# Mix phase pipelined two units earlier, with its tail work respread across engines, and a per-group first top-k in routing

A Trainium2 kernel in raw Bass, reviewed for correctness before it was run.

## The reference

~~~python
import math
import jax, jax.numpy as jnp
from jax import lax
import numpy as np
D_MODEL = 1024
BATCH = 1
SEQ = 1024
DEPTH = 1
HEAD_DIM = 64
FOX_HEADS = 8
SWA_HEADS = 8
SWA_KV_HEADS = 2
SWA_GROUP = SWA_HEADS // SWA_KV_HEADS
FOX_W = FOX_HEADS * HEAD_DIM
SWA_QW = SWA_HEADS * HEAD_DIM
SWA_KVW = SWA_KV_HEADS * HEAD_DIM
MIX_WIDTH = FOX_W + SWA_QW
WINDOW = 128
Q_BLOCK = 128
ROPE_THETA = 10000.0
OFF_FQ = 0
OFF_FK = OFF_FQ + FOX_W
OFF_FV = OFF_FK + FOX_W
OFF_FF = OFF_FV + FOX_W
OFF_SQ = OFF_FF + FOX_HEADS
OFF_SK = OFF_SQ + SWA_QW
OFF_SV = OFF_SK + SWA_KVW
IN_COLS = OFF_SV + SWA_KVW
PEER_HEADS = 8
N_KEYS = 128
N_EXPERTS = N_KEYS * N_KEYS
PEER_DKEY = 256
PEER_HALF = PEER_DKEY // 2
PEER_TOPK = 16
PEER_TOK_BLOCK = 128
LN_EPS = 1e-5
ALPHA = (2.0 * DEPTH) ** 0.25
BETA = (8.0 * DEPTH) ** -0.25
kernel_name = "hymba_fox_swa_sink_peer_deepnorm"
def layer_norm(x, g, b):
    xf = x.astype(jnp.float32)
    mu = jnp.mean(xf, axis=-1, keepdims=True)
    var = jnp.mean(jnp.square(xf - mu), axis=-1, keepdims=True)
    return ((xf - mu) * lax.rsqrt(var + LN_EPS) * g.astype(jnp.float32) + b.astype(jnp.float32)).astype(x.dtype)
def rope(x, pos):
    half = HEAD_DIM // 2
    inv = ROPE_THETA ** (-jnp.arange(half, dtype=jnp.float32) / half)
    ang = pos.astype(jnp.float32)[:, None] * inv[None, :]
    cos = jnp.cos(ang)[None, :, None, :]
    sin = jnp.sin(ang)[None, :, None, :]
    xf = x.astype(jnp.float32)
    x1, x2 = xf[..., :half], xf[..., half:]
    return jnp.concatenate([x1 * cos - x2 * sin, x2 * cos + x1 * sin], axis=-1).astype(x.dtype)
def forgetting_attention(q, k, v, f_logit):
    B, S, H, D = q.shape
    c = jnp.cumsum(jax.nn.log_sigmoid(f_logit.astype(jnp.float32)), axis=1)
    c = jnp.transpose(c, (0, 2, 1))
    scale = D ** -0.5
    outs = []
    for i in range(S // Q_BLOCK):
        q0, q1 = i * Q_BLOCK, (i + 1) * Q_BLOCK
        s = jnp.einsum('bqhd,bkhd->bhqk', q[:, q0:q1], k[:, :q1],
                       preferred_element_type=jnp.float32) * scale
        bias = c[:, :, q0:q1, None] - c[:, :, None, :q1]
        causal = (q0 + jnp.arange(Q_BLOCK))[:, None] >= jnp.arange(q1)[None, :]
        s = jnp.where(causal[None, None], s + bias, -jnp.inf)
        p = jax.nn.softmax(s, axis=-1)
        outs.append(jnp.einsum('bhqk,bkhd->bqhd', p.astype(v.dtype), v[:, :q1]))
    return jnp.concatenate(outs, axis=1)
def sliding_window_attention(q, k, v, sinks):
    B, S, H, D = q.shape
    nb = S // WINDOW
    scale = D ** -0.5
    qb = q.reshape(B, nb, WINDOW, SWA_KV_HEADS, SWA_GROUP, D)
    def banded(t):
        tb = t.reshape(B, nb, WINDOW, SWA_KV_HEADS, D)
        prev = jnp.pad(tb, ((0, 0), (1, 0), (0, 0), (0, 0), (0, 0)))[:, :-1]
        return jnp.concatenate([prev, tb], axis=2)
    kb, vb = banded(k), banded(v)
    s = jnp.einsum('bnqkgd,bnjkd->bnkgqj', qb, kb, preferred_element_type=jnp.float32) * scale
    r = jnp.arange(WINDOW)[:, None]
    j = jnp.arange(2 * WINDOW)[None, :]
    diff = r + WINDOW - j
    in_window = (diff >= 0) & (diff < WINDOW)
    key_pos = jnp.arange(nb)[:, None] * WINDOW - WINDOW + jnp.arange(2 * WINDOW)[None, :]
    mask = in_window[None] & (key_pos >= 0)[:, None, :]
    s = jnp.where(mask[None, :, None, None], s, -jnp.inf)
    sink = sinks.astype(jnp.float32).reshape(SWA_KV_HEADS, SWA_GROUP)[None, None, :, :, None, None]
    sink = jnp.broadcast_to(sink, s.shape[:-1] + (1,))
    p = jax.nn.softmax(jnp.concatenate([s, sink], axis=-1), axis=-1)[..., :-1]
    o = jnp.einsum('bnkgqj,bnjkd->bnqkgd', p.astype(v.dtype), vb)
    return o.reshape(B, S, H, D)
def peer_ffn(x, w_query, sub_keys, expert_u, expert_v):
    B, S, Dm = x.shape
    xt = x.reshape((B * S) // PEER_TOK_BLOCK, PEER_TOK_BLOCK, Dm)
    def block(xb):
        tb = xb.shape[0]
        q = (xb @ w_query).reshape(tb, PEER_HEADS, 2, PEER_HALF)
        s = jnp.einsum('thpc,hpnc->thpn', q, sub_keys, preferred_element_type=jnp.float32)
        top_s, top_i = lax.top_k(s, PEER_TOPK)
        cand_s = (top_s[:, :, 0, :, None] + top_s[:, :, 1, None, :]).reshape(tb, PEER_HEADS, PEER_TOPK * PEER_TOPK)
        cand_i = (top_i[:, :, 0, :, None] * N_KEYS + top_i[:, :, 1, None, :]).reshape(tb, PEER_HEADS, PEER_TOPK * PEER_TOPK)
        best_s, best_pos = lax.top_k(cand_s, PEER_TOPK)
        idx = jnp.take_along_axis(cand_i, best_pos, axis=-1)
        g = jax.nn.softmax(best_s, axis=-1)
        u = expert_u[idx]
        h = jax.nn.gelu(jnp.einsum('thkd,td->thk', u, xb, preferred_element_type=jnp.float32), approximate=False)
        w = (g * h).astype(xb.dtype)
        return jnp.einsum('thk,thkd->td', w, expert_v[idx])
    return lax.map(block, xt).reshape(B, S, Dm)
def setup_inputs(seed: int = 0) -> dict:
    key = jax.random.key(seed)
    ks = jax.random.split(key, 14)
    f32 = jnp.float32
    nrm = lambda k, shape: jax.random.normal(k, shape, dtype=f32)
    x = nrm(ks[0], (BATCH, SEQ, D_MODEL))
    w_in = nrm(ks[1], (DEPTH, D_MODEL, IN_COLS)) * D_MODEL ** -0.5
    b_forget = 0.1 * nrm(ks[2], (DEPTH, FOX_HEADS))
    swa_sinks = 0.1 * nrm(ks[3], (DEPTH, SWA_HEADS))
    w_out = nrm(ks[4], (DEPTH, MIX_WIDTH, D_MODEL)) * MIX_WIDTH ** -0.5 * BETA
    ln1_g = 1.0 + 0.01 * nrm(ks[5], (DEPTH, D_MODEL))
    ln1_b = 0.01 * nrm(ks[6], (DEPTH, D_MODEL))
    w_query = nrm(ks[7], (DEPTH, D_MODEL, PEER_HEADS * PEER_DKEY)) * D_MODEL ** -0.5
    sub_keys = nrm(ks[8], (DEPTH, PEER_HEADS, 2, N_KEYS, PEER_HALF)) * PEER_HALF ** -0.5
    expert_u = nrm(ks[9], (DEPTH, N_EXPERTS, D_MODEL)) * D_MODEL ** -0.5
    expert_v = nrm(ks[10], (DEPTH, N_EXPERTS, D_MODEL)) * BETA
    ln2_g = 1.0 + 0.01 * nrm(ks[11], (DEPTH, D_MODEL))
    ln2_b = 0.01 * nrm(ks[12], (DEPTH, D_MODEL))
    return {"x": x, "w_in": w_in, "b_forget": b_forget, "swa_sinks": swa_sinks, "w_out": w_out,
            "ln1_g": ln1_g, "ln1_b": ln1_b, "w_query": w_query, "sub_keys": sub_keys,
            "expert_u": expert_u, "expert_v": expert_v, "ln2_g": ln2_g, "ln2_b": ln2_b}
def reference(x, w_in, b_forget, swa_sinks, w_out, ln1_g, ln1_b, w_query, sub_keys,
              expert_u, expert_v, ln2_g, ln2_b):
    B, S, _ = x.shape
    pos = jnp.arange(S)
    for l in range(DEPTH):
        proj = x @ w_in[l]
        fq = proj[..., OFF_FQ:OFF_FK].reshape(B, S, FOX_HEADS, HEAD_DIM)
        fk = proj[..., OFF_FK:OFF_FV].reshape(B, S, FOX_HEADS, HEAD_DIM)
        fv = proj[..., OFF_FV:OFF_FF].reshape(B, S, FOX_HEADS, HEAD_DIM)
        ff = proj[..., OFF_FF:OFF_SQ] + b_forget[l]
        sq = rope(proj[..., OFF_SQ:OFF_SK].reshape(B, S, SWA_HEADS, HEAD_DIM), pos)
        sk = rope(proj[..., OFF_SK:OFF_SV].reshape(B, S, SWA_KV_HEADS, HEAD_DIM), pos)
        sv = proj[..., OFF_SV:IN_COLS].reshape(B, S, SWA_KV_HEADS, HEAD_DIM)
        fox_out = forgetting_attention(fq, fk, fv, ff).reshape(B, S, FOX_W)
        swa_out = sliding_window_attention(sq, sk, sv, swa_sinks[l]).reshape(B, S, SWA_QW)
        mix = jnp.concatenate([fox_out, swa_out], axis=-1) @ w_out[l]
        x = layer_norm(ALPHA * x + mix, ln1_g[l], ln1_b[l])
        ffn = peer_ffn(x, w_query[l], sub_keys[l], expert_u[l], expert_v[l])
        x = layer_norm(ALPHA * x + ffn, ln2_g[l], ln2_b[l])
    return x
_drawn_inputs = setup_inputs
def setup_inputs(seed=0):
    import zlib
    import numpy as np
    out = dict(_drawn_inputs(seed))
    spreads = {}
    factors = {'swa_sinks': 51.754, 'ln2_g': 32.004, 'ln2_b': 32.65}
    for name, (base, spread) in spreads.items():
        noise = np.random.default_rng([zlib.crc32(name.encode()), seed]).standard_normal(out[name].shape)
        drawn = base * np.exp(spread * noise) if base else spread * noise
        out[name] = __import__('jax').numpy.asarray(drawn.astype(out[name].dtype))
    for name, factor in factors.items():
        out[name] = (out[name] * factor).astype(out[name].dtype)
    return out
~~~

## The kernel before

This version passed the check below.

Parts that the change does not touch are left out, as marked.

~~~python
from contextlib import ExitStack
from dataclasses import dataclass
import numpy as np
import concourse.bass as bass
from concourse import mybir
P = 128
D_MODEL = 1024
SEQ = 1024
KD = D_MODEL // P
TILES = SEQ // P
HEAD_DIM = 64
FOX_HEADS = 8
SWA_HEADS = 8
PAIRS = FOX_HEADS // 2
N_KEYS = 128
PEER_HEADS = 8
TOPK = 16
SETS = 2 * PEER_HEADS
CHUNK = 32
GROUP = 4
GATHERED = 3
DENSE = TILES - GATHERED
TOKENS = DENSE * P
PAIRED = N_KEYS // GROUP // 2
TURNS = PAIRED // 2
SHARE = PEER_HEADS * TOPK // TURNS
PICKS = SHARE * GATHERED
TAKES = 2 * TURNS * PICKS
RING = 6
DOWN_TILES = [[t for t in range(DENSE) if min(t, GROUP - 1) == q] for q in range(GROUP)]
LN_EPS = 1e-5
ALPHA = 2.0 ** 0.25
SCALE = HEAD_DIM ** -0.5
LOW = -3.0e38
# ... lines 35 to 37 left out
ALU = mybir.AluOpType
ACT = mybir.ActivationFunctionType
AX = mybir.AxisListType
UNITS = 2 * TILES
PROBS = 4
FOX_CHUNKS = 6
SWA_CHUNKS = 4
FOX_SHARES = (4, 4, 4, 4, 4, 4, 3, 3, 2, 3, 3, 2, 2, 2, 2, 2)
FOX_PROJECTED = (1, 3, 5, 8, 11, 15)
LAST_FOX_SHARES = [(0, 0)] * UNITS
LAST_FOX_PROJECTED, LAST_FOX_TURNED, LAST_FOX_SECOND = {}, {}, {}
# ... lines 49 to 57 left out
OUT_CAST = 12
# ... lines 59 to 80 left out
def attention_phase(nc, x_t, w_fox, w_swa, w_skv, w_forget, b_forget, sinks, w_out, consts, mixed_t, wide, early,
                    x1_t, ident, iota, local):
    with ExitStack() as ctx:
        sb = lambda name, shape, dt=F32: ctx.enter_context(nc.sbuf_tensor("att_" + name, shape, dt))
        sem = lambda name: ctx.enter_context(nc.semaphore(name))
# ... lines 86 to 126 left out
        s_psum = [ctx.enter_context(nc.psum_tensor(f"s_psum{k}", [P, 2, 512], F32)) for k in range(2)]
        t_psum = [ctx.enter_context(nc.psum_tensor(f"t_psum{k}", [P, 512], F32)) for k in range(2)]
        o_psum = ctx.enter_context(nc.psum_tensor("a_o_psum", [P, 2, P], F32))
        p_psum = ctx.enter_context(nc.psum_tensor("p_psum", [P, 512], F32))
# ... lines 131 to 149 left out
        with nc.Block() as block:
# ... lines 151 to 196 left out
            def _(pe):
                def products(out, left, right, start, stop):
                    for a, b in ((0, 0), (0, 1), (1, 0)):
                        mm = pe.matmul(out, left(a), right(b), start=start and a + b == 0, stop=stop and a == 1)
                    return mm
                def project_fox(pair, kp, first, last):
                    for piece in range(first, last):
                        chunk, c = divmod(piece, KD)
# ... lines 205 to 218 left out
                        if c == KD - 1:
                            mm.then_inc(chunk_done, 1)
                def project_swa(pair, kp, first, last):
                    for piece in range(first, last):
                        chunk = min(piece // KD, 2) + (piece == 2 * KD + 1)
# ... lines 224 to 281 left out
                mm.then_inc(bcast_done, 1)
                def scores(pair, kp, qb):
                    u, length = 2 * qb, (qb + 1) * P
                    if qb == 0:
# ... lines 286 to 361 left out
            def _(dve):
                for c in range(KD):
                    dve.wait_ge(x_hi, c + 1)
                    dve.tensor_tensor(xt[:, 1, c], x_raw[:, c], xt[:, 0, c], ALU.subtract).then_inc(x_lo, 1)
                    if c == 0:
                        dve.wait_ge(w_hi, 2)
                        dve.tensor_tensor(w_f[:, 1], w_f_raw[:, :, :], w_f[:, 0], ALU.subtract).then_inc(w_lo, 1)
                        dve.tensor_tensor(w_kv[:, 1], w_kv_raw, w_kv[:, 0], ALU.subtract).then_inc(w_lo, 1)
                dve.wait_ge(const_in, 16 * 9)
                dve.tensor_copy(ident16[:, :], ident[:, :]).then_inc(const_made, 1)
# ... lines 372 to 382 left out
                dve.wait_ge(f_step, 4)
                dve.tensor_tensor(f_tmp[0], f_tmp[0], f_tmp[2], ALU.subtract).then_inc(f_step, 1)
                dve.wait_ge(f_step, 5)
                dve.wait_ge(const_made, 4)
# ... lines 387 to 412 left out
                def bias_and_max(pair, u):
# ... lines 414 to 425 left out
                    dve.tensor_reduce(neg_max[:, u % PROBS, 0:1], probs[:, u % PROBS, 0:length], AX.X, ALU.max,
                                      negate=True).then_inc(max_done, 1)
                def scale_out(pair, u):
                    qb, hh, n = u // 2, u % 2, UNITS * pair + u
# ... lines 430 to 465 left out
            def _(pool):
                for n in range(2 * PAIRS):
# ... lines 468 to 473 left out
                    else:
                        raw_w, split = w_raw[:, 0], w_sq[:, k]
                        if pair >= 2:
                            pool.wait_ge(chunk_done, FOX_CHUNKS * PAIRS + SWA_CHUNKS * (pair - 2) + 2)
                    pool.tensor_copy(split[:, 0], raw_w).then_inc(pair_hi, 1)
                    pool.wait_ge(pair_hi, n + 1)
                    pool.tensor_tensor(split[:, 1], raw_w, split[:, 0], ALU.subtract).then_inc(pair_lo, 1)
                for c in range(KD):
                    pool.wait_ge(w_o_hi, c + 1)
                    pool.tensor_tensor(xt[:, 1, c], w_o_raw[c], xt[:, 0, c], ALU.subtract).then_inc(w_o_lo, 1)
            @block.scalar
            def _(act):
# ... lines 486 to 573 left out
def mix_phase(nc, mixed_t, x_rows, ln1_g, ln1_b, w_query, sub_keys, x1_rows, x1_split, wide, early, x1_t, ident,
              keys, local, g_psum, q_done):
    units = TILES * PAIRS
    with ExitStack() as ctx:
        sb = lambda name, shape, dt=F32: ctx.enter_context(nc.sbuf_tensor("mx_" + name, shape, dt))
        sem = lambda name: ctx.enter_context(nc.semaphore("mx_" + name))
# ... lines 580 to 595 left out
        acc = [ctx.enter_context(nc.psum_tensor(f"mx_acc{k}", [P, D_MODEL], F32)) for k in range(2)]
        t_psum = ctx.enter_context(nc.psum_tensor("mx_t_psum", [P, 4 * P], F32))
        o_psum = ctx.enter_context(nc.psum_tensor("mx_o_psum", [P, 2, P], F32))
        ln_in, keys_in, sets_in = sem("ln_in"), sem("keys_in"), sem("sets_in")
        mixed_in = [sem(f"mixed_in{k}") for k in range(2)]
        rows_in = [sem(f"rows_in{k}") for k in range(2)]
# ... lines 602 to 606 left out
        moments_done, std_done, rstd_step = sem("moments_done"), sem("std_done"), sem("rstd_step")
        centred, x1_done, turned = sem("centred"), sem("x1_done"), sem("turned")
        x1_t_ready, hi_ready, lo_ready = sem("x1_t_ready"), sem("hi_ready"), sem("lo_ready")
        x1_stored = [sem(f"x1_stored{k}") for k in range(2)]
        split_stored = [sem(f"split_stored{k}") for k in range(2)]
        def window(n):
            t = n // PAIRS
            first = P * max(t - 1, 0)
            return t, n % PAIRS, first, (t + 1) * P - first
        NORM, TURN, STEPS = 2 * PAIRS, 3 * PAIRS - 1, units + PAIRS + 3
        with nc.Block() as block:
            @block.sync
            def _(sp):
                def load_mixed(t):
                    sp.dma_start(mixed[:, t % 2], mixed_t[t]).then_inc(mixed_in[t % 2], 16)
                def load_rows(t):
                    sp.dma_start(rows[:, t % 2], x_rows[t]).then_inc(rows_in[t % 2], 16)
                load_mixed(0)
                load_rows(0)
                sp.dma_start(ln_g[:, :], ln1_g.partition_broadcast(P)).then_inc(ln_in, 16)
                sp.dma_start(ln_b[:, :], ln1_b.partition_broadcast(P)).then_inc(ln_in, 16)
                load_mixed(1)
                load_rows(1)
                for t in range(TILES):
                    k = t % 2
                    if t + 2 < TILES:
                        sp.wait_ge(mix_done, t + 1)
                        load_mixed(t + 2)
                    sp.wait_ge(x1_done, t + 1)
                    sp.dma_start(x1_rows[t], rows[:, k]).then_inc(x1_stored[k], 16)
                    sp.dma_start(w_q[:, 2 * t:2 * t + 2], w_query[:, 2 * t:2 * t + 2]
                                 ).then_inc(sets_in if t < 4 else keys_in, 16)
                    if t + 2 < TILES:
                        sp.wait_ge(x1_stored[k], 16 * (t // 2 + 1))
                        sp.wait_ge(turned, t + 1)
                        load_rows(t + 2)
                    sp.wait_ge(lo_ready, t + 1)
                    sp.dma_start(x1_split[t], split[:, k]).then_inc(split_stored[k], 16)
                sp.dma_start(keys[:, :, :], sub_keys).then_inc(keys_in, 16)
                for k in range(2):
                    sp.wait_ge(x1_stored[k], 16 * (TILES // 2))
                    sp.wait_ge(split_stored[k], 16 * (TILES // 2))
                sp.wait_ge(keys_in, 16 * (TILES - 4 + 1))
            @block.tensor
            def _(pe):
                def score(n):
                    t, j, first, width = window(n)
                    if n > 0:
                        pe.wait_ge(exp_done, n)
                    for g in range(2):
                        rows_of = slice(HEAD_DIM * g, HEAD_DIM * g + HEAD_DIM)
                        pe.matmul(g_psum[:, g, 0:width], sq_t[j][rows_of, t * P:(t + 1) * P],
                                  sk_t[rows_of, first:first + width], start=True, stop=True)
                    for g in range(2):
                        mm = pe.matmul(g_psum[:, g, 0:width], ident16, masks16[:, 2 * P - width:2 * P],
# ... lines 662 to 687 left out
                def mix(t, c):
                    if c == 0:
                        pe.wait_ge(mixed_in[t % 2], 16 * (t // 2 + 1))
                        if t >= 2:
                            pe.wait_ge(hi_ready, t - 1)
                    if c >= PAIRS:
                        pe.wait_ge(out_copied, PAIRS * t + c - PAIRS + 1)
                    for a, b in ((0, 0), (0, 1), (1, 0)):
                        left = mixed[:, t % 2, a, c] if c < PAIRS else near[:, t % 2, a, c - PAIRS]
                        for half in range(2):
                            mm = pe.matmul(acc[t % 2][:, half * 512:half * 512 + 512], left,
                                           w_o[:, b, c, half * 512:half * 512 + 512],
                                           start=(c == 0 and a + b == 0), stop=(c == KD - 1 and a == 1))
                    if c == KD - 1:
                        mm.then_inc(mix_done, 1)
                def turn_x1(t):
                    pe.wait_ge(x1_done, t + 1)
                    for c in range(KD):
                        mm = pe.transpose(acc[t % 2][:, c * P:(c + 1) * P], rows[:, t % 2, c * P:(c + 1) * P], ident)
                    mm.then_inc(turned, 1)
                def first_queries():
                    pe.wait_ge(sets_in, 16 * 4)
                    pe.wait_ge(x1_t_ready, DENSE + 1)
                    for unit in range(8):
                        for c in range(KD):
                            mm = pe.matmul(g_psum[:, unit // 4, unit % 4 * P:unit % 4 * P + P], w_q[:, unit, c],
                                           x1_t[:, c, DENSE * P:(DENSE + 1) * P],
                                           start=(c == 0), stop=(c == KD - 1))
                        if unit % 4 == 3:
                            mm.then_inc(q_done, 1)
                score(0)
                for n in range(STEPS):
                    mixed_tile, c = n // PAIRS - 1, 2 * (n % PAIRS)
                    if n < units:
                        turn_probs(n)
                    if 0 < n <= units:
                        turn_out(n - 1)
                    if n + 1 < units:
                        score(n + 1)
                    if n >= TURN and (n - TURN) % PAIRS == 0 and (n - TURN) // PAIRS < TILES - 1:
                        turn_x1((n - TURN) // PAIRS)
                    if 0 <= mixed_tile < TILES:
                        mix(mixed_tile, c)
                    if n < units:
                        values(n)
                    if 0 <= mixed_tile < TILES:
                        mix(mixed_tile, c + 1)
                first_queries()
                turn_x1(TILES - 1)
            @block.vector
            def _(dve):
                def copy_out(n):
                    t, j = n // PAIRS, n % PAIRS
                    dve.wait_ge(out_turned, n + 1)
                    if j == 0 and t >= 2:
                        dve.wait_ge(mix_done, t - 1)
                    dve.tensor_copy(near[:, t % 2, 0, j], o_psum[:, 1]).then_inc(out_high, 1)
                    dve.wait_ge(out_high, n + 1)
                    dve.tensor_tensor(near[:, t % 2, 1, j], o_psum[:, 1], near[:, t % 2, 0, j], ALU.subtract
                                      ).then_inc(out_copied, 1)
                def maxima(n):
                    (t, j, _, width), k = window(n), n % 2
                    dve.wait_ge(scored, n + 1)
                    dve.tensor_reduce(neg_max[:, k], g_psum[:, :, 0:width], AX.X, ALU.max, negate=True
                                      ).then_inc(max_step, 1)
                    dve.wait_ge(max_step, n + 1)
                    dve.tensor_tensor(neg_max[:, k], neg_max[:, k], neg_sink[:, j], ALU.min).then_inc(neg_max_made, 1)
                    dve.wait_ge(neg_max_made, n + 1)
                    dve.tensor_tensor(sink_exp[:, k], neg_max[:, k], neg_sink[:, j], ALU.subtract).then_inc(gap_made, 1)
                def scale_out(n):
                    k = n % 2
# ... lines 759 to 768 left out
                    scaled.then_inc(out_scaled, 1)
                def norm(t, stage_no):
                    row = rows[:, t % 2]
                    if stage_no == 0:
# ... lines 773 to 785 left out
                    else:
                        if t == 0:
                            dve.wait_ge(ln_in, 32)
                        dve.scalar_tensor_tensor(row, row, moments[:, 0:1], ln_g[:, :], ALU.subtract, ALU.mult
                                                 ).then_inc(centred, 1)
                        dve.wait_ge(centred, t + 1)
                        dve.scalar_tensor_tensor(row, row, rstd[:, :], ln_b[:, :], ALU.mult, ALU.add).then_inc(x1_done, 1)
                dve.memset(eps[:, :], LN_EPS).then_inc(eps_set, 1)
                maxima(0)
                for n in range(STEPS):
                    if 0 < n <= units:
                        copy_out(n - 1)
                    if n + 1 < units:
                        maxima(n + 1)
                    if n < units:
                        scale_out(n)
                    if n >= NORM and (n - NORM) % PAIRS < 3:
                        norm((n - NORM) // PAIRS, (n - NORM) % PAIRS)
            @block.scalar
            def _(act):
                def copy_turned(n):
                    width = window(n)[3]
                    act.wait_ge(probs_turned, n + 1)
                    if n > 0:
                        act.wait_ge(values_done, n)
                    act.activation(probs_t[:, :].rearrange("p (g n) -> p g n", g=2)[:, :, 0:width],
                                   t_psum[:, :].rearrange("p (g n) -> p g n", g=2)[:, :, 0:width],
                                   ACT.Copy).then_inc(turn_copied, 1)
# ... lines 814 to 825 left out
                def copy_x1(t):
# ... lines 827 to 829 left out
                    for half in range(2):
                        cp = act.activation(x1_t[:, 4 * half:4 * half + 4, t * P:(t + 1) * P],
                                            source[:, 4 * half:4 * half + 4], ACT.Copy)
                    cp.then_inc(x1_t_ready, 1)
                    if t >= 2:
                        act.wait_ge(split_stored[k], 16 * (t // 2))
                    for half in range(2):
                        cp = act.activation(split[:, k, 0, 4 * half:4 * half + 4], source[:, 4 * half:4 * half + 4],
                                            ACT.Copy)
                    cp.then_inc(hi_ready, 1)
                act.wait_ge(eps_set, 1)
                exponentials(0)
                for n in range(STEPS):
                    if n < units:
                        copy_turned(n)
                    if n > NORM and (n - NORM) % PAIRS == 1:
                        root((n - NORM) // PAIRS)
                    if n + 1 < units:
                        exponentials(n + 1)
                    if n >= TURN and (n - TURN) % PAIRS == 0 and (n - TURN) // PAIRS < TILES - 1:
                        copy_x1((n - TURN) // PAIRS)
                copy_x1(TILES - 1)
            @block.gpsimd
            def _(pool):
                for t in range(TILES):
                    pool.wait_ge(x1_t_ready, t + 1)
                    pool.wait_ge(hi_ready, t + 1)
                    pool.tensor_tensor(split[:, t % 2, 1], x1_t[:, :, t * P:(t + 1) * P], split[:, t % 2, 0],
                                       ALU.subtract).then_inc(lo_ready, 1)
def routing_phase(nc, gates, pick_index, pick_gate, wide, early, x1_t, ident, iota, keys, gates_psum, q_done,
                  load_early):
    with ExitStack() as ctx:
        sem = lambda name: ctx.enter_context(nc.semaphore(name))
        def tiles_in(scope):
            return lambda name, shape, dt=F32: scope.enter_context(nc.sbuf_tensor("rt_" + name, shape, dt))
        w_q = early.rearrange("p (s c n) -> p s c n", s=SETS, c=KD)
        t_psum = [ctx.enter_context(nc.psum_tensor(f"r_t_psum{k}", [P, 512], F32)) for k in range(2)]
        s_psum = [ctx.enter_context(nc.psum_tensor(f"r_s_psum{k}", [P, 512], F32)) for k in range(2)]
        g_psum = [gates_psum[:, k].rearrange("p (j n) -> p j n", n=N_KEYS) for k in range(2)]
        sb = tiles_in(ctx)
        q_t = sb("q_t", [P, 4, 4, P])
        scores = sb("scores", [P, SETS, N_KEYS])
        top = sb("top", [P, SETS, TOPK])
        top_u = sb("top_u", [P, SETS, TOPK], U32)
        top_i = sb("top_i", [P, 2, TOPK, PEER_HEADS], BF16)
        FEW = 4
        SUMS = FEW * TOPK + (TOPK - FEW) * FEW
# ... lines 877 to 886 left out
        keys_t = sb("keys_t", [P, P // 8, 2, 8], BF16)
        gates_t = sb("gates_t", [P, P // 8, 2, 8], BF16)
        gate_t = sb("gate_t", [P, P])
        HOTS = 2
        BATCH = 8
        hot = sb("hot", [P, HOTS, 4, BATCH // 2, N_KEYS, 2], BF16)
        key_table = sb("key_table", [P, N_KEYS, 2], BF16)
        stage = wide.rearrange("p (k r) (h t) -> p k (r h) t", k=2, t=CHUNK)
        q_copied, s_done, s_copied = sem("q_copied"), sem("s_done"), sem("s_copied")
        top_step, floated = sem("top_step"), sem("floated")
        cand_made, cand_step, pair_step, low_placed, halved, soft_step, exp_done = (
            sem("cand_made"), sem("cand_step"), sem("pair_step"), sem("low_placed"), sem("halved"), sem("soft_step"), sem("r_exp_done"))
        find_dve, picked_ready = sem("find_dve"), sem("picked_ready")
        table_made, high_made, gate_split, kept = sem("table_made"), sem("high_made"), sem("gate_split"), sem("kept")
        picks_turned, picks_copied = sem("picks_turned"), sem("picks_copied")
        hot_made, hot_by_pool, summed_gates, g_copied = sem("hot_made"), sem("hot_by_pool"), sem("summed_gates"), sem("g_copied")
        stage_stored = [sem(f"stage_stored{k}") for k in range(2)]
        SLOTS = P // BATCH
        POOL_BOTH, POOL_LOW = (0, 1, 2, 15), (4, 5, 6, 7, 8)
        POOL_SLOTS = tuple(sorted(POOL_BOTH + POOL_LOW))
        DVE_SLOTS = tuple(m for m in range(SLOTS) if m not in POOL_BOTH)
# ... lines 908 to 912 left out
        CHUNKS = P // CHUNK
        PASTS = (DENSE - 2) * CHUNKS // 2
        def tile_of(s):
            return (DENSE + s) % TILES if isinstance(s, int) else s - GATHERED
        UNITS_DONE = (2, 4, 6, 8, 9, 10, 11, 12, 13, 14, 15, 16, 16, 16, 16, 16)
        SCORES_SLOT = (5, 6, 9, 13)
        PRODUCTS_SLOT = 6
        SOFTMAX_SLOT = PRODUCTS_SLOT + 4
        with nc.Block() as block:
# ... lines 922 to 939 left out
            def _(pe):
                def query(t, unit):
                    n, j = unit // 4, unit % 4
                    if j == 0 and past(t):
# ... lines 944 to 949 left out
                def key_scores(t, n, picks=0):
                    pe.wait_ge(q_copied, 4 * t + n + 1)
                    if n >= 2 or past(t):
                        pe.wait_ge(s_copied, 4 * t + n - 1)
                    if n == 0 and past(picks):
                        pe.wait_ge(picks_copied, picks)
# ... lines 956 to 959 left out
                def turn_picks(d, scored):
                    pe.wait_ge(picked_ready, d + GATHERED + 1)
                    pe.wait_ge(s_copied, scored)
                    for j in range(3):
                        mm = pe.transpose(s_psum[0][:, j * P:(j + 1) * P], picked[:, j], ident)
# ... lines 965 to 1011 left out
            def _(act):
# ... lines 1013 to 1021 left out
                def copy_scores(t, n):
                    act.wait_ge(s_done, 4 * t + n + 1)
                    if n == 0 and past(t):
                        act.wait_ge(top_step, 5 * t)
                    act.activation(scores[:, 4 * n:4 * n + 4].rearrange("p j n -> p (j n)"),
                                   s_psum[n % 2][:, :], ACT.Copy).then_inc(s_copied, 1)
                def softmax(t):
                    act.wait_ge(soft_step, 3 * t + 1)
                    act.activation(best[:, :, :], best[:, :, :], ACT.Exp).then_inc(exp_done, 1)
                def copy_gates(d, m):
                    for four in range(2):
                        token = (BATCH * m + 4 * four) % CHUNK
                        chunk, k = BATCH * m // CHUNK, BATCH * m // CHUNK % 2
                        act.wait_ge(summed_gates, 2 * (SLOTS * d + m) + four + 1 + 2 * HOTS)
                        if token == 0:
                            act.wait_ge(stage_stored[k], 16 * (CHUNKS // 2 * d + chunk // 2 + 1))
                        act.activation(stage[:, k, :, token:token + 4].rearrange("p h t -> p t h"),
                                       g_psum[four][:, :, :], ACT.Copy).then_inc(g_copied, 1)
                def step(d, more=True):
                    s = d + GATHERED
                    act.wait_ge(picks_turned, d + 1)
# ... lines 1043 to 1068 left out
            def _(pool):
                def products(t):
                    tops = top[:, :, :].rearrange("p (h s) a -> p h s a", s=2)
                    pool.wait_ge(top_step, 5 * t + 4)
                    pool.nop(nofuse=True)
                    for i0, i1, js in ((0, FEW, TOPK), (FEW, TOPK, FEW)):
# ... lines 1075 to 1080 left out
                def float_index(t):
                    pool.wait_ge(top_step, 5 * t + 5)
                    pool.nop(nofuse=True)
                    pool.tensor_copy(top_i[:, :, :, :], top_u[:, :, :].rearrange("p (h s) a -> p s a h", s=2)
                                     ).then_inc(floated, 1)
                def gate_batch(d, m):
                    n, slot, first = SLOTS * d + m, m % HOTS, 0 if m in POOL_BOTH else 1
# ... lines 1088 to 1094 left out
                def step(d):
                    t = d + GATHERED
                    pool.wait_ge(picks_copied, d)
                    pool.tensor_tensor(gates_t[:, :, 1], gate_t[:, :].rearrange("p (m n) -> p m n", n=BATCH),
                                       gates_t[:, :, 0], ALU.subtract).then_inc(gate_split, 1)
                    pool.wait_ge(gate_split, d)
                    pool.nop(nofuse=True)
# ... lines 1102 to 1117 left out
            def _(dve):
                tops = (lambda s, a: top[:, s, 8 * a:8 * a + 8], lambda s, a: top_u[:, s, 8 * a:8 * a + 8])
                def top_of_sets(t, stage_no):
                    if stage_no == 0:
                        dve.wait_ge(s_copied, 4 * t + 4)
                    else:
                        dve.wait_ge(top_step, 5 * t + stage_no)
                    if stage_no == 1:
                        dve.wait_ge(floated, t + 1)
                    dve.nop(nofuse=True)
                    for s in range(SETS):
                        if stage_no in (0, 3):
                            op = dve.max(tops[0](s, stage_no // 3), scores[:, s])
                        elif stage_no in (1, 4):
                            op = dve.max_index(tops[1](s, stage_no // 4), tops[0](s, stage_no // 4), scores[:, s])
                        else:
                            op = dve.match_replace(scores[:, s], tops[0](s, 0), scores[:, s], LOW)
                    op.then_inc(top_step, 1)
                def top_of_products(t, stage_no):
                    if stage_no == 0:
                        dve.wait_ge(cand_made, t + 1)
                    else:
                        dve.wait_ge(cand_step, 5 * t + stage_no)
                    dve.nop(nofuse=True)
                    for h in range(PEER_HEADS):
                        a = stage_no // 3
                        place = pos[:, h * TOPK + 8 * a:h * TOPK + 8 * a + 8]
                        if stage_no in (0, 3):
                            op = dve.max(best[:, h, 8 * a:8 * a + 8], cand[:, h])
                        elif stage_no in (1, 4):
                            op = dve.max_index(place, best[:, h, 8 * a:8 * a + 8], cand[:, h])
                        else:
                            op = dve.match_replace(cand[:, h], best[:, h, 0:8], cand[:, h], LOW)
                    op.then_inc(cand_step, 1)
                def find_low(t):
# ... lines 1153 to 1162 left out
                    dve.tensor_tensor(best[:, :, :], best[:, :, :],
                                      gate_sum[:, :].unsqueeze(2).broadcast_to([P, PEER_HEADS, TOPK]),
                                      ALU.subtract).then_inc(soft_step, 1)
                    dve.wait_ge(pair_step, 6 * t + 3)
                    by_head = "p (h k) -> p k h"
                    dve.tensor_tensor(pair_i[:, 0], pair_u[:, 0].rearrange(by_head, k=TOPK),
                                      pair_u[:, 1].rearrange(by_head, k=TOPK), ALU.max).then_inc(pair_step, 1)
                    dve.wait_ge(pair_step, 6 * t + 4)
                    dve.tensor_scalar(pair_f[:, :, :], pair_i[:, 0], -float(FEW), -float(first), ALU.mult, ALU.add
# ... lines 1172 to 1182 left out
                    dve.wait_ge(find_dve, 4 * t + 1)
                    dve.wait_ge(floated, t + 2)
                    dve.tensor_tensor(found[:, 1], found[:, 1], top_i[:, 1].unsqueeze(2).broadcast_to(
                        [P, TOPK, TOPK, PEER_HEADS]), ALU.mult).then_inc(find_dve, 1)
                def find_high(t):
# ... lines 1188 to 1191 left out
                    dve.wait_ge(find_dve, 4 * t + 3)
                    dve.wait_ge(floated, t + 2)
                    dve.tensor_tensor(found[:, 0], found[:, 0], top_i[:, 0].unsqueeze(2).broadcast_to(
                        [P, TOPK, TOPK, PEER_HEADS]), ALU.mult).then_inc(find_dve, 1)
# ... lines 1196 to 1210 left out
                def pick_gates(t):
# ... lines 1212 to 1215 left out
                    dve.tensor_tensor(picked[:, 2].rearrange("p (h k) -> p h k", k=TOPK), best[:, :, :],
                                      gate_sum[:, :].unsqueeze(2).broadcast_to([P, PEER_HEADS, TOPK]),
                                      ALU.mult).then_inc(picked_ready, 1)
                def pick(t, slot, picks):
                    if slot < 5:
                        top_of_sets(t, slot)
# ... lines 1222 to 1243 left out
                def one_hots(d, m):
# ... lines 1245 to 1252 left out
                    if m in POOL_BOTH and shared(d):
                        return
                    halves = 1 if m in POOL_LOW and shared(d) else 2
                    dve.wait_ge(high_made, n + 1)
                    if m in (0, DVE_SLOTS[0]):
                        dve.wait_ge(gate_split, d + 1)
                    dve.tensor_tensor(hot[:, slot, 2:2 + halves],
                                      hot[:, slot, 0].unsqueeze(1).broadcast_to([P, halves, BATCH // 2, N_KEYS, 2]),
                                      by_pair(gates_t[:, m, 0:halves].rearrange("p k n -> p (k n)")).rearrange(
                                          "p (k j) n two -> p k j n two", k=halves), ALU.mult).then_inc(hot_made, 1)
                dve.tensor_copy(key_table[:, :, :], iota.unsqueeze(2).broadcast_to([P, N_KEYS, 2])
                                ).then_inc(table_made, 1)
                dve.tensor_copy(places[:, :, :], iota[:, 0:TOPK].unsqueeze(2).broadcast_to(
                    [P, TOPK, PEER_HEADS * TOPK])).then_inc(table_made, 1)
                dve.wait_ge(table_made, 2)
                for t in range(GATHERED + 1):
                    for slot in range(SLOTS):
                        pick(t, slot, 1)
                    if t < GATHERED:
                        keep_picks(t)
                with dve.Fori(1, DENSE) as d:
                    pick(d + GATHERED, 0, d + 1)
                    for slot in range(SLOTS):
                        if slot + 1 < SLOTS:
                            pick(d + GATHERED, slot + 1, d + 1)
                        one_hots(d - 1, slot)
                for slot in range(SLOTS):
                    one_hots(DENSE - 1, slot)
HALVES = ((0, (DENSE + 1) // 2), ((DENSE + 1) // 2, DENSE // 2))
EARLY = DENSE * 2 * KD * P // 2 + 4 * D_MODEL
# ... lines 1283 to 1291 left out
def expert_phase(nc, u_blocks, v_blocks, u_rows, v_rows, gates, ln2_g, ln2_b, out,
# ... lines 1293 to 1295 left out
    WEIGHED = GROUP * groups // 2 + 2
    FIRST_UNIT, MIDDLE_UNIT = DENSE, DENSE * (WEIGHED // GROUP) + WEIGHED % GROUP
    with ExitStack() as ctx:
        sb = lambda name, shape, dt: ctx.enter_context(nc.sbuf_tensor(name, shape, dt))
        sem = lambda name: ctx.enter_context(nc.semaphore(name))
# ... lines 1301 to 1323 left out
        h_psum = [ctx.enter_context(nc.psum_tensor(f"h_psum{k}", [P, 2, 512], F32)) for k in range(2)]
        o_psum = [ctx.enter_context(nc.psum_tensor(f"o_psum{k}", [P, D_MODEL], F32)) for k in range(2)]
# ... lines 1326 to 1339 left out
        with nc.Block() as block:
# ... lines 1341 to 1458 left out
            def _(dve):
# ... lines 1460 to 1473 left out
                def low_of_u(b, k, n):
# ... lines 1475 to 1478 left out
                    dve.tensor_tensor(u_split[:, k, 1], u_raw[:, k].rearrange("p (c n) -> p c n", c=KD),
                                      u_split[:, k, 0], ALU.subtract).then_inc(u_lo_done, 1)
                def split_v_lo(b, p, q, n):
                    dve.wait_ge(v_in[q % 2], 16 * n)
# ... lines 1483 to 1513 left out
                def take_until(last_take):
# ... lines 1515 to 1520 left out
                    taken[0] = max(taken[0], last_take)
                def due(unit):
                    if unit <= FIRST_UNIT:
                        return 0
# ... lines 1525 to 1651 left out
def shape_constants():
# ... lines 1653 to 1664 left out
    return {
# ... lines 1666 to 1668 left out
        "cos": np.tile(np.cos(angle).astype(np.float32), (P // half, 1)),
        "sin": np.tile(np.sin(angle).astype(np.float32), (P // half, 1)),
        "masks": masks,
        "iota": np.tile(np.arange(P, dtype=np.float32), (P, 1)),
    }
def column_blocks(w):
    return np.ascontiguousarray(w.reshape(KD, P, -1, P).transpose(2, 1, 0, 3))
def laid_out(x, w_in, b_forget, swa_sinks, w_out, ln1_g, ln1_b, w_query, sub_keys, expert_u, expert_v,
             ln2_g, ln2_b):
    fox = FOX_HEADS * HEAD_DIM
# ... lines 1679 to 1705 left out
def build(nc, dram, out):
    mixed_t = nc.dram_tensor("mixed_t", (TILES, P, 2, PAIRS, P), BF16, kind="Internal").ap()
    x1_rows = nc.dram_tensor("x1_rows", (TILES, P, D_MODEL), F32, kind="Internal").ap()
    x1_split = nc.dram_tensor("x1_split", (TILES, P, 2, KD, P), BF16, kind="Internal").ap()
    gates = nc.dram_tensor("gates", (P, TOKENS // CHUNK, N_KEYS, CHUNK), F32, kind="Internal").ap()
    with ExitStack() as ctx:
        sb = lambda name, shape, dt=F32: ctx.enter_context(nc.sbuf_tensor(name, shape, dt))
        sem = lambda name: ctx.enter_context(nc.semaphore(name))
# ... lines 1714 to 1720 left out
        def load_early(sp):
# ... lines 1722 to 1726 left out
            for k in range(2):
                load_block(sp, v_raw, dram["v_blocks"], v_in, k, k)
        def load_rows_of_x1(sp, first, last):
            for t in range(first, last):
                sp.dma_start(wide[:, t], x1_rows[(DENSE + t) % TILES]
                             ).then_inc(acc_in if t < GATHERED else dense_in, 16)
        with ExitStack() as routing, ExitStack() as attention:
            rt = lambda name, shape, dt=F32: routing.enter_context(nc.sbuf_tensor(name, shape, dt))
            at = lambda name, shape, dt=F32: attention.enter_context(nc.sbuf_tensor(name, shape, dt))
            x1_t, keys = rt("x1_t", [P, KD, SEQ])[:, :, :], rt("keys", [P, SETS, N_KEYS])[:, :, :]
            ident, iota = rt("ident_sb", [P, P])[:, :], rt("iota_sb", [P, N_KEYS])[:, :]
            q_done = routing.enter_context(nc.semaphore("q_done"))
# ... lines 1739 to 1745 left out
            g_psum = routing.enter_context(nc.psum_tensor("g_psum", [P, 2, 512], F32))
# ... lines 1747 to 1755 left out
def kernel(**inputs):
# ... lines 1757 to 1760 left out
    dram = {name: nc.dram_tensor(name, a.shape, F32, kind="ExternalInput").ap() for name, a in arrays.items()}
    out = nc.dram_tensor("out", (TILES, P, D_MODEL), F32, kind="ExternalOutput").ap()
# ... lines 1763 to 1766 left out
~~~

## The change

The output projection, layer norm and transpose of each token tile start half a tile earlier against the sliding-window units, through a new `MIX` offset, which shortens the mix loop by two steps. Weight and key loads are issued sooner, the first queries are split around the last transpose, and the low half of the last tile's split moves from GpSimd to the Vector engine through a shared helper `low_half`. In routing, the first tile's top-k runs per group of four sets as each group of scores arrives, so it need not wait for all sixteen sets.

~~~diff
--- before.py
+++ after.py
@@ -612,9 +612,15 @@
         def window(n):
             t = n // PAIRS
             first = P * max(t - 1, 0)
             return t, n % PAIRS, first, (t + 1) * P - first
-        NORM, TURN, STEPS = 2 * PAIRS, 3 * PAIRS - 1, units + PAIRS + 3
+        MIX = PAIRS // 2
+        NORM, TURN, STEPS = MIX + PAIRS, MIX + 2 * PAIRS - 1, units + PAIRS + 1
+        def low_half(engine, t):
+            engine.wait_ge(x1_t_ready, t + 1)
+            engine.wait_ge(hi_ready, t + 1)
+            engine.tensor_tensor(split[:, t % 2, 1], x1_t[:, :, t * P:(t + 1) * P], split[:, t % 2, 0],
+                                 ALU.subtract).then_inc(lo_ready, 1)
         with nc.Block() as block:
             @block.sync
             def _(sp):
                 def load_mixed(t):
@@ -626,24 +632,24 @@
                 sp.dma_start(ln_g[:, :], ln1_g.partition_broadcast(P)).then_inc(ln_in, 16)
                 sp.dma_start(ln_b[:, :], ln1_b.partition_broadcast(P)).then_inc(ln_in, 16)
                 load_mixed(1)
                 load_rows(1)
+                sp.dma_start(keys[:, :, :], sub_keys).then_inc(keys_in, 16)
                 for t in range(TILES):
                     k = t % 2
                     if t + 2 < TILES:
                         sp.wait_ge(mix_done, t + 1)
                         load_mixed(t + 2)
+                    sp.dma_start(w_q[:, 2 * t:2 * t + 2], w_query[:, 2 * t:2 * t + 2]
+                                 ).then_inc(sets_in if t < 4 else keys_in, 16)
                     sp.wait_ge(x1_done, t + 1)
                     sp.dma_start(x1_rows[t], rows[:, k]).then_inc(x1_stored[k], 16)
-                    sp.dma_start(w_q[:, 2 * t:2 * t + 2], w_query[:, 2 * t:2 * t + 2]
-                                 ).then_inc(sets_in if t < 4 else keys_in, 16)
                     if t + 2 < TILES:
                         sp.wait_ge(x1_stored[k], 16 * (t // 2 + 1))
                         sp.wait_ge(turned, t + 1)
                         load_rows(t + 2)
                     sp.wait_ge(lo_ready, t + 1)
                     sp.dma_start(x1_split[t], split[:, k]).then_inc(split_stored[k], 16)
-                sp.dma_start(keys[:, :, :], sub_keys).then_inc(keys_in, 16)
                 for k in range(2):
                     sp.wait_ge(x1_stored[k], 16 * (TILES // 2))
                     sp.wait_ge(split_stored[k], 16 * (TILES // 2))
                 sp.wait_ge(keys_in, 16 * (TILES - 4 + 1))
@@ -704,21 +710,21 @@
                     pe.wait_ge(x1_done, t + 1)
                     for c in range(KD):
                         mm = pe.transpose(acc[t % 2][:, c * P:(c + 1) * P], rows[:, t % 2, c * P:(c + 1) * P], ident)
                     mm.then_inc(turned, 1)
-                def first_queries():
+                def first_queries(first, last):
                     pe.wait_ge(sets_in, 16 * 4)
                     pe.wait_ge(x1_t_ready, DENSE + 1)
-                    for unit in range(8):
+                    for unit in range(first, last):
                         for c in range(KD):
                             mm = pe.matmul(g_psum[:, unit // 4, unit % 4 * P:unit % 4 * P + P], w_q[:, unit, c],
                                            x1_t[:, c, DENSE * P:(DENSE + 1) * P],
                                            start=(c == 0), stop=(c == KD - 1))
                         if unit % 4 == 3:
                             mm.then_inc(q_done, 1)
                 score(0)
                 for n in range(STEPS):
-                    mixed_tile, c = n // PAIRS - 1, 2 * (n % PAIRS)
+                    mixed_tile, c = (n - MIX) // PAIRS, 2 * ((n - MIX) % PAIRS)
                     if n < units:
                         turn_probs(n)
                     if 0 < n <= units:
                         turn_out(n - 1)
@@ -731,10 +737,11 @@
                     if n < units:
                         values(n)
                     if 0 <= mixed_tile < TILES:
                         mix(mixed_tile, c + 1)
-                first_queries()
+                first_queries(0, 4)
                 turn_x1(TILES - 1)
+                first_queries(4, 8)
             @block.vector
             def _(dve):
                 def copy_out(n):
                     t, j = n // PAIRS, n % PAIRS
@@ -800,8 +807,9 @@
                     if n < units:
                         scale_out(n)
                     if n >= NORM and (n - NORM) % PAIRS < 3:
                         norm((n - NORM) // PAIRS, (n - NORM) % PAIRS)
+                low_half(dve, TILES - 1)
             @block.scalar
             def _(act):
                 def copy_turned(n):
                     width = window(n)[3]
@@ -850,13 +858,10 @@
                         copy_x1((n - TURN) // PAIRS)
                 copy_x1(TILES - 1)
             @block.gpsimd
             def _(pool):
-                for t in range(TILES):
-                    pool.wait_ge(x1_t_ready, t + 1)
-                    pool.wait_ge(hi_ready, t + 1)
-                    pool.tensor_tensor(split[:, t % 2, 1], x1_t[:, :, t * P:(t + 1) * P], split[:, t % 2, 0],
-                                       ALU.subtract).then_inc(lo_ready, 1)
+                for t in range(TILES - 1):
+                    low_half(pool, t)
 def routing_phase(nc, gates, pick_index, pick_gate, wide, early, x1_t, ident, iota, keys, gates_psum, q_done,
                   load_early):
     with ExitStack() as ctx:
         sem = lambda name: ctx.enter_context(nc.semaphore(name))
@@ -892,9 +897,9 @@
         hot = sb("hot", [P, HOTS, 4, BATCH // 2, N_KEYS, 2], BF16)
         key_table = sb("key_table", [P, N_KEYS, 2], BF16)
         stage = wide.rearrange("p (k r) (h t) -> p k (r h) t", k=2, t=CHUNK)
         q_copied, s_done, s_copied = sem("q_copied"), sem("s_done"), sem("s_copied")
-        top_step, floated = sem("top_step"), sem("floated")
+        first_step, top_step, floated = sem("first_step"), sem("top_step"), sem("floated")
         cand_made, cand_step, pair_step, low_placed, halved, soft_step, exp_done = (
             sem("cand_made"), sem("cand_step"), sem("pair_step"), sem("low_placed"), sem("halved"), sem("soft_step"), sem("r_exp_done"))
         find_dve, picked_ready = sem("find_dve"), sem("picked_ready")
         table_made, high_made, gate_split, kept = sem("table_made"), sem("high_made"), sem("gate_split"), sem("kept")
@@ -1132,8 +1137,27 @@
                             op = dve.max_index(tops[1](s, stage_no // 4), tops[0](s, stage_no // 4), scores[:, s])
                         else:
                             op = dve.match_replace(scores[:, s], tops[0](s, 0), scores[:, s], LOW)
                     op.then_inc(top_step, 1)
+                def first_top_of_sets():
+                    for n in range(SETS // 4):
+                        done, before = (top_step, 0) if n == SETS // 4 - 1 else (first_step, 5 * n)
+                        for stage_no in range(5):
+                            if stage_no == 0:
+                                dve.wait_ge(s_copied, n + 1)
+                            else:
+                                dve.wait_ge(done, before + stage_no)
+                            if stage_no == 1:
+                                dve.wait_ge(floated, 1)
+                            dve.nop(nofuse=True)
+                            for s in range(4 * n, 4 * n + 4):
+                                if stage_no in (0, 3):
+                                    op = dve.max(tops[0](s, stage_no // 3), scores[:, s])
+                                elif stage_no in (1, 4):
+                                    op = dve.max_index(tops[1](s, stage_no // 4), tops[0](s, stage_no // 4), scores[:, s])
+                                else:
+                                    op = dve.match_replace(scores[:, s], tops[0](s, 0), scores[:, s], LOW)
+                            op.then_inc(done, 1)
                 def top_of_products(t, stage_no):
                     if stage_no == 0:
                         dve.wait_ge(cand_made, t + 1)
                     else:
@@ -1264,10 +1288,11 @@
                                 ).then_inc(table_made, 1)
                 dve.tensor_copy(places[:, :, :], iota[:, 0:TOPK].unsqueeze(2).broadcast_to(
                     [P, TOPK, PEER_HEADS * TOPK])).then_inc(table_made, 1)
                 dve.wait_ge(table_made, 2)
+                first_top_of_sets()
                 for t in range(GATHERED + 1):
-                    for slot in range(SLOTS):
+                    for slot in range(5 if t == 0 else 0, SLOTS):
                         pick(t, slot, 1)
                     if t < GATHERED:
                         keep_picks(t)
                 with dve.Fori(1, DENSE) as d:
~~~

## The check

The check is the build for the chip, then a run in the instruction-level simulator with its race detector on. The run must end, and the outputs must be finite and agree with the reference within bounds. The ways it can end:

A. it passes
B. a data race: two accesses to the same memory (SBUF, PSUM or DRAM) that nothing orders, a PSUM bank conflict among them
C. a semaphore race: a wait that different increments can meet, or an increment or clear that is not ordered with a wait and can change what the wait sees
D. deadlock or hang: instructions wait on each other for ever, whether the build finds the cycle, the simulator stops, or the run times out
E. NaN or inf turns up in an output or on the way
F. wrong values: finite, but they differ from the reference by more than the check allows
G. a read of memory that was never written or still holds another tile's data, or an access out of bounds
H. the build refuses the kernel: no space, an operand or instruction that the hardware rules do not allow, or a check of the builder such as low-precision accumulation
I. the chip stops the program with an error

## The review, before the run

**Pipeline offsets.** With PAIRS 4, `MIX` is 2, `NORM` 6, `TURN` 9 and `STEPS` 37.
- `mix(t, ·)` runs at PE steps 4t+2 to 4t+5, norm at DVE steps 4t+6 to 4t+8, and `turn_x1(t)` at 4t+9.
- The tightest operand is `mix(t, 7)` at step 4t+5. It waits for `out_copied` 4t+4, which `copy_out(4t+3)` supplies at DVE step 4t+4. Safe.
- The tail fits. Mix of tile 7 ends at step 33 and norm of tile 7 takes steps 34 to 36. The turn of tile 6 is at 33, and tile 7 is turned after the loop.

**PSUM `acc`.** `mix(t, 0)` at 4t+2 waits `hi_ready` t-1. ACT gives that after `copy_x1(t-2)` in step 4t+1, just behind `turn_x1(t-2)` on PE. Norm reads `acc` before `x1_done`, and the turn waits for `x1_done`. No cycle found.

**`near`, `mixed`, `rows`.** `copy_out` at j 0 waits `mix_done` t-1, which is reached at PE step 4t-3. `load_mixed(t+2)` still follows `mix_done` t+1. `load_rows(t+2)` still follows `x1_stored` and `turned`.

**`g_psum`.** `x1_t_ready` 6 now comes at ACT step 29, before `exponentials(31)` at step 30, so it no longer covers the last score tile. `turn_probs(31)` reads those probabilities earlier on PE, so its wait should cover this; its lines are not shown.

**Early loads.** `keys` is a separate tensor that attention does not receive, and `w_q` fills `early`. The totals are unchanged: `sets_in` 4×16, `keys_in` 5×16, each waited for only at its total. An alias of `early` in the unseen lines is a small risk.

**Routing.** Groups 0 to 2 count `first_step` to 15 with bases 0, 5 and 10. Group 3 counts `top_step` 1 to 5. Pool's waits for 4 and 5 and ACT's wait for `5 * t` keep their meaning, because group 3 comes last on the in-order Vector queue. The `floated` wait for 1 is the old one at t 0. Starting at slot 5 for t 0 drops only `top_of_sets`, as far as the shown lines tell.

**`lo_ready`: the doubtful place.** Before, only Pool incremented it, so count t+1 always meant tile t. Now Pool makes seven increments (tiles 0 to 6) and `low_half(dve, TILES - 1)` makes one. SP still runs `sp.wait_ge(lo_ready, t + 1)` for every t.

The wait for 7, at t 6, needs Pool's seventh increment. Six from Pool plus the one from DVE also reach 7. What holds DVE back is the following:
- It waits `x1_t_ready` 8 and `hi_ready` 8, both from ACT's `copy_x1(7)`.
- `copy_x1(7)` waits `split_stored[1]` at 16·3, the store of tile 5. SP issued that store after `lo_ready` 6. So waits up to 6 are safe.
- `turn_x1(7)` waits `x1_done` 8. The rows of tile 7 were loaded in SP iteration 5, before that iteration's `lo_ready` wait.

None of these follows Pool's `low_half(6)` or SP's wait for 7. ACT proceeds from `copy_x1(6)` to `copy_x1(7)` without asking for Pool's result. Nothing therefore orders the DVE increment against Pool's seventh or against that wait.

If the DVE increment came first, SP would store `split[:, 0]` while Pool still writes its low half for tile 6. In ordinary timing Pool finishes first, since norm and turn of tile 7 lie between. Values would then be right, but a checker that asks which increments can meet a wait has cause to object. In several other places the kernel avoids such sharing: `mixed_in`, `x1_stored` and `split_stored` are split by parity, and `hot_made` is separate from `hot_by_pool`.

A separate semaphore for the last tile, or a DVE wait for `lo_ready` 7 before its own increment, would close this.

**Numerics.** The same subtraction runs on the same operands, so no shift is expected.

Least trusted: the shared `lo_ready` count at SP's t 6.

A 14%, B 7%, C 70%, D 3%, E 1%, F 2%, G 1%, H 1%, I 1%.

Forecast: C.

## The result

The version failed with a semaphore race.

~~~text
SemaphoreRace: DVE (I-6418) increments semaphore 189:mx_lo_ready from 7 to 8 and is not ordered after SP (I-4474)'s wait for it >= 7, which can be met by Pool (I-6759) (incremented it to 7) and also by this update: on hardware the wait may pass after either.
~~~

## The repair

A later version passed the same check. Against the failing version:

~~~diff
--- before.py
+++ after.py
@@ -609,23 +609,18 @@
         x1_t_ready, hi_ready, lo_ready = sem("x1_t_ready"), sem("hi_ready"), sem("lo_ready")
         x1_stored = [sem(f"x1_stored{k}") for k in range(2)]
         split_stored = [sem(f"split_stored{k}") for k in range(2)]
         def window(n):
             t = n // PAIRS
             first = P * max(t - 1, 0)
             return t, n % PAIRS, first, (t + 1) * P - first
         MIX = PAIRS // 2
         NORM, TURN, STEPS = MIX + PAIRS, MIX + 2 * PAIRS - 1, units + PAIRS + 1
-        def low_half(engine, t):
-            engine.wait_ge(x1_t_ready, t + 1)
-            engine.wait_ge(hi_ready, t + 1)
-            engine.tensor_tensor(split[:, t % 2, 1], x1_t[:, :, t * P:(t + 1) * P], split[:, t % 2, 0],
-                                 ALU.subtract).then_inc(lo_ready, 1)
         with nc.Block() as block:
             @block.sync
             def _(sp):
                 def load_mixed(t):
                     sp.dma_start(mixed[:, t % 2], mixed_t[t]).then_inc(mixed_in[t % 2], 16)
                 def load_rows(t):
                     sp.dma_start(rows[:, t % 2], x_rows[t]).then_inc(rows_in[t % 2], 16)
                 load_mixed(0)
                 load_rows(0)
@@ -802,19 +797,18 @@
                 for n in range(STEPS):
                     if 0 < n <= units:
                         copy_out(n - 1)
                     if n + 1 < units:
                         maxima(n + 1)
                     if n < units:
                         scale_out(n)
                     if n >= NORM and (n - NORM) % PAIRS < 3:
                         norm((n - NORM) // PAIRS, (n - NORM) % PAIRS)
-                low_half(dve, TILES - 1)
             @block.scalar
             def _(act):
                 def copy_turned(n):
                     width = window(n)[3]
                     act.wait_ge(probs_turned, n + 1)
                     if n > 0:
                         act.wait_ge(values_done, n)
                     act.activation(probs_t[:, :].rearrange("p (g n) -> p g n", g=2)[:, :, 0:width],
                                    t_psum[:, :].rearrange("p (g n) -> p g n", g=2)[:, :, 0:width],
@@ -853,20 +847,23 @@
                     if n > NORM and (n - NORM) % PAIRS == 1:
                         root((n - NORM) // PAIRS)
                     if n + 1 < units:
                         exponentials(n + 1)
                     if n >= TURN and (n - TURN) % PAIRS == 0 and (n - TURN) // PAIRS < TILES - 1:
                         copy_x1((n - TURN) // PAIRS)
                 copy_x1(TILES - 1)
             @block.gpsimd
             def _(pool):
-                for t in range(TILES - 1):
-                    low_half(pool, t)
+                for t in range(TILES):
+                    pool.wait_ge(x1_t_ready, t + 1)
+                    pool.wait_ge(hi_ready, t + 1)
+                    pool.tensor_tensor(split[:, t % 2, 1], x1_t[:, :, t * P:(t + 1) * P], split[:, t % 2, 0],
+                                       ALU.subtract).then_inc(lo_ready, 1)
 def routing_phase(nc, gates, pick_index, pick_gate, wide, early, x1_t, ident, iota, keys, gates_psum, q_done,
                   load_early):
     with ExitStack() as ctx:
         sem = lambda name: ctx.enter_context(nc.semaphore(name))
         def tiles_in(scope):
             return lambda name, shape, dt=F32: scope.enter_context(nc.sbuf_tensor("rt_" + name, shape, dt))
         w_q = early.rearrange("p (s c n) -> p s c n", s=SETS, c=KD)
         t_psum = [ctx.enter_context(nc.psum_tensor(f"r_t_psum{k}", [P, 512], F32)) for k in range(2)]
         s_psum = [ctx.enter_context(nc.psum_tensor(f"r_s_psum{k}", [P, 512], F32)) for k in range(2)]
~~~

## Which parts matter

Each of these was run through the same check:

- only the part of the repair at lines 811 to 811 (from `low_half(dve, TILES - 1)`) of the failing version: deadlocked ("DeadlockException: Deadlock detected! / simulate(): machine quiescent with 5 timeline(s) still parked — deadlock: /   core 0 I-4479: parked on SemWait { wait: SyncWait { sync_type: semaphore, id: 189, ant_name: Some("mx_lo_ready"), wait_mode: sem_ge_imm, wait_value: Some(8), wait_reg: None }, receive_overhead_ns: 0 }")
- only the part of the repair at lines 862 to 863 (from `for t in range(TILES - 1):`) of the failing version: failed with a semaphore race, as before
- the repair without its part at lines 618 to 622 (from `def low_half(engine, t):`) of the failing version: passed the check

## Why

**The lines.** In the version that passed, Pool alone raised `lo_ready`, once per tile from 0 to 7. The change cut Pool's loop to `for t in range(TILES - 1):`, which makes seven increments. It put the eighth on another engine with `low_half(dve, TILES - 1)`. SP's use of `lo_ready` was left as it was: on every trip it runs `sp.wait_ge(lo_ready, t + 1)` and then stores `split[:, k]`.

**The arithmetic.** SP's wait for 7 belongs to t = 6 and is meant to show that tile 6's low half is written. With one in-order producer, a count of 7 includes the seventh increment. With two producers, six increments from Pool plus one from DVE also make 7. In the simulated run Pool raised the semaphore to 7 and DVE then raised it from 7 to 8. The values came in the intended order, and the tool objected because DVE's increment is not ordered after SP's wait for 7, so that wait could be met by either engine.

**What DVE does wait for.** `low_half(dve, 7)` waits for `x1_t_ready` 8 and `hi_ready` 8, both from ACT's `copy_x1(7)`.
- Before `hi_ready` 8, that call runs `act.wait_ge(split_stored[k], 16 * (t // 2))`, which for t = 7 is `split_stored[1]` at 48.
- The third store on that semaphore is tile 5's, issued after SP's wait for 6. The DVE increment therefore follows SP's waits for 1 to 6.
- The store of tile 6 counts on `split_stored[0]`, which ACT does not wait for again before `hi_ready` 8. No printed line ties DVE's increment to Pool's `low_half(6)` or to SP's wait for 7.

SP's wait for 8, at t = 7, needs all eight increments, so it was not ambiguous.

**What removes it.** Two parts of the repair are needed together.
- Removing only the DVE call leaves seven increments. Pool's loop ends after tile 6, while SP's last trip waits for 8. The tool shows that wait parked on `mx_lo_ready` with value 8. No instruction is left to make the eighth increment, so this is a missing increment and not a cycle. The message does not name the other four parked timelines.
- Restoring only Pool's eight trips leaves DVE's increment in place. Nine increments then come from two engines, and the check again reports a semaphore race.
- Putting back the helper `def low_half` while keeping the rest of the repair still passes. Nothing calls it by then, so deleting it is tidying.

With both parts, each count t+1 again means that Pool has finished tile t. That is a cure: the second path to 7 no longer exists. It gives up moving the last tile's subtraction to DVE.

**What is not at fault.** The repaired version keeps the `MIX` offset, the earlier loads, the split `first_queries` and `first_top_of_sets`, and it passes.

**What is not settled.** Keeping the last subtraction on DVE with a semaphore of its own, waited for by SP at t = 7 in place of `lo_ready` 8, should also remove the ambiguity (not run). A DVE wait for `lo_ready` 7 ahead of its increment would put Pool's seventh first. Whether the checker accepts that is not run.

## On a chip

If DVE's increment landed before Pool's seventh, SP could store `split[:, 0]` to `x1_split[6]` with a low half still holding tile 4's values or only partly written, with no error; `load_early` reads `x1_split[t]` only for t in `range(DENSE)`, 0 to 4, so this would not reach the output. That needs Pool's subtraction for tile 6 to lag past tile 7's norm, transpose and ACT copies, so it looks unlikely in ordinary timing. This rests on the code and on the tool's words "on hardware the wait may pass after either"; no chip run is shown.

## The review in hindsight

The review was right in letter and cause. The deciding step was to count increments per engine instead of in total: "Six from Pool plus the one from DVE also reach 7." It then asked what holds DVE back. It used `split_stored[1]` at 16·3 to clear the waits up to 6 and found nothing that covers the wait for 7. That picked out the very wait the tool names, and it also expected Pool to come first in ordinary timing, as happened in the run.

One flaw is small. "A separate semaphore for the last tile, or a DVE wait for `lo_ready` 7 before its own increment, would close this" is stated as certain. Neither was run, and the second leaves DVE's increment unordered after SP's wait for 7, which is how the tool words its complaint, so acceptance by the checker should have been marked as open.

## What to carry to other kernels

When a change moves one trip of a loop to another engine, list every semaphore that trip raises and count the increments per engine, not only in total. For each wait below the final total, ask whether a different mix of engines can reach the same value and what orders the second engine after it. An unchanged total shows at most that there are enough increments for the last wait. When undoing such a move, change both ends together: here one end alone gave a deadlock and the other left the race.
